# Rebalancing background modulation work, operand spilling and prefetch distance across the layer-0 MLP and the odd projection

A Trainium2 kernel in Tile, reviewed for correctness before it was run.

## The reference

~~~python
import jax, jax.numpy as jnp
from jax import lax
import numpy as np
D_MODEL = 1024
BATCH = 1
SEQ = 1024
DEPTH = 2
GRID_W = 64
CTX_LEN = 256
EPS = 1e-6
MLA_HEADS = 8
MLA_NOPE = 64
MLA_ROPE = 32
MLA_V = 64
MLA_Q_RANK = 384
MLA_KV_RANK = 256
MLA_SCALE = (MLA_NOPE + MLA_ROPE) ** -0.5
ROPE_BASE = 10000.0
Q_BLOCK = 128
CM_CHUNK = 128
CM_GROUPS = 4
CM_GROUP_DIM = 128
CM_WIDTH = CM_GROUPS * CM_GROUP_DIM
GLA_HEADS = 4
GLA_DK = 128
GLA_DV = 256
GLA_GATE_RANK = 16
GLA_TAU = 16.0
GLA_CHUNK = 64
D_FF = 4 * D_MODEL
E_Q = MLA_Q_RANK
E_KV = E_Q + MLA_KV_RANK
E_R = E_KV + MLA_ROPE
E_U = E_R + CM_WIDTH
EVEN_IN = E_U + CM_WIDTH
EVEN_MIX = MLA_HEADS * MLA_V + CM_WIDTH
O_K = GLA_HEADS * GLA_DK
O_V = O_K + GLA_HEADS * GLA_DV
O_ZF = O_V + GLA_GATE_RANK
O_ZB = O_ZF + GLA_GATE_RANK
O_Q = O_ZB + GLA_HEADS * GLA_DK
ODD_MIX = GLA_HEADS * GLA_DV
ODD_IN = O_Q + ODD_MIX
N_EVEN = (DEPTH + 1) // 2
N_ODD = DEPTH // 2
kernel_name = "hybrid_mla_chunkmlp_gla_dit"
F32 = jnp.float32
def rmsnorm(x, g):
    xf = x.astype(F32)
    y = xf * lax.rsqrt(jnp.mean(xf * xf, axis=-1, keepdims=True) + EPS)
    return (y * g.astype(F32)).astype(x.dtype)
def modulate(h, shift, scale):
    return h * (1.0 + scale) + shift
def axial_rope_tables(length):
    rows = length // GRID_W
    r = jnp.repeat(jnp.arange(rows, dtype=F32), GRID_W)
    col = jnp.tile(jnp.arange(GRID_W, dtype=F32), rows)
    half = MLA_ROPE // 2
    inv = ROPE_BASE ** (-jnp.arange(0, half, 2, dtype=F32) / half)
    ang_r = r[:, None] * inv
    ang_c = col[:, None] * inv
    ang = jnp.concatenate([ang_r, ang_r, ang_c, ang_c], axis=-1)
    return jnp.cos(ang), jnp.sin(ang)
def apply_axial_rope(x, cos, sin):
    xs = x.reshape(x.shape[:-1] + (2, 2, MLA_ROPE // 4))
    rot = jnp.stack([-xs[..., 1, :], xs[..., 0, :]], axis=-2).reshape(x.shape)
    return (x.astype(F32) * cos + rot.astype(F32) * sin).astype(x.dtype)
def mla_kv(ckv_raw, kr_raw, kv_norm, w_ukv, cos, sin):
    ckv = rmsnorm(ckv_raw, kv_norm)
    kv = (ckv @ w_ukv).reshape(ckv.shape[:-1] + (MLA_HEADS, MLA_NOPE + MLA_V))
    k_rope = kr_raw if cos is None else apply_axial_rope(kr_raw, cos, sin)
    return kv[..., :MLA_NOPE], k_rope, kv[..., MLA_NOPE:]
def mla_q(cq_raw, q_norm, w_uq, cos, sin):
    q = (rmsnorm(cq_raw, q_norm) @ w_uq).reshape(cq_raw.shape[:-1] + (MLA_HEADS, MLA_NOPE + MLA_ROPE))
    q_nope, q_rope = q[..., :MLA_NOPE], q[..., MLA_NOPE:]
    if cos is not None:
        q_rope = apply_axial_rope(q_rope, cos[:, None, :], sin[:, None, :])
    return q_nope, q_rope
def mla_attend(q_nope, q_rope, k_nope, k_rope, v):
    s = (jnp.einsum('bqhd,bkhd->bhqk', q_nope, k_nope, preferred_element_type=F32)
         + jnp.einsum('bqhd,bkd->bhqk', q_rope, k_rope, preferred_element_type=F32)) * MLA_SCALE
    p = jax.nn.softmax(s, axis=-1).astype(v.dtype)
    return jnp.einsum('bhqk,bkhd->bqhd', p, v)
def mla_attend_blocks(q_nope, q_rope, k_nope, k_rope, v):
    B, L = q_nope.shape[:2]
    nb = L // Q_BLOCK
    qn = q_nope.reshape(B, nb, Q_BLOCK, MLA_HEADS, MLA_NOPE).transpose(1, 0, 2, 3, 4)
    qr = q_rope.reshape(B, nb, Q_BLOCK, MLA_HEADS, MLA_ROPE).transpose(1, 0, 2, 3, 4)
    out = lax.map(lambda qs: mla_attend(qs[0], qs[1], k_nope, k_rope, v), (qn, qr))
    return out.transpose(1, 0, 2, 3, 4).reshape(B, L, MLA_HEADS, MLA_V)
def chunk_mlp(u_raw, v_raw, v_norm, ws, bs):
    B, L = u_raw.shape[:2]
    n = L // CM_CHUNK
    u = jax.nn.gelu(u_raw)
    v = jax.nn.gelu(v_raw).reshape(B, n, CM_CHUNK, CM_GROUPS, CM_GROUP_DIM)
    v = rmsnorm(v, v_norm)
    v = jnp.einsum('gts,bnsgc->bntgc', ws, v) + bs.T[:, :, None]
    return u * v.reshape(B, L, CM_WIDTH)
def even_mixer(hl, hc, w_in, q_norm, w_uq, kv_norm, w_ukv, cm_norm, cm_ws, cm_bs, w_out, cos, sin, need_ctx):
    B, L = hl.shape[:2]
    pl = hl @ w_in
    if need_ctx:
        pc = hc @ w_in
        kvc = pc[..., E_Q:E_R]
    else:
        kvc = hc @ w_in[:, E_Q:E_R]
    kc_n, kc_r, vc = mla_kv(kvc[..., :MLA_KV_RANK], kvc[..., MLA_KV_RANK:], kv_norm, w_ukv, None, None)
    kl_n, kl_r, vl = mla_kv(pl[..., E_Q:E_KV], pl[..., E_KV:E_R], kv_norm, w_ukv, cos, sin)
    ql_n, ql_r = mla_q(pl[..., :E_Q], q_norm, w_uq, cos, sin)
    k_n = jnp.concatenate([kl_n, kc_n], axis=1)
    k_r = jnp.concatenate([kl_r, kc_r], axis=1)
    v_all = jnp.concatenate([vl, vc], axis=1)
    al = mla_attend_blocks(ql_n, ql_r, k_n, k_r, v_all)
    ml = chunk_mlp(pl[..., E_R:E_U], pl[..., E_U:], cm_norm, cm_ws, cm_bs)
    yl = jnp.concatenate([al.reshape(B, L, MLA_HEADS * MLA_V), ml], axis=-1) @ w_out
    yc = None
    if need_ctx:
        qc_n, qc_r = mla_q(pc[..., :E_Q], q_norm, w_uq, None, None)
        ac = mla_attend(qc_n, qc_r, kc_n, kc_r, vc)
        mc = chunk_mlp(pc[..., E_R:E_U], pc[..., E_U:], cm_norm, cm_ws, cm_bs)
        Lc = hc.shape[1]
        yc = jnp.concatenate([ac.reshape(B, Lc, MLA_HEADS * MLA_V), mc], axis=-1) @ w_out
    return yl, yc
def gla_log_decay(z, w_up, b):
    g = (z @ w_up + b).astype(F32)
    return (jax.nn.log_sigmoid(g) / GLA_TAU).reshape(z.shape[:2] + (GLA_HEADS, GLA_DK))
def gla_chunked(q, k, v, logd, s0):
    B, L = q.shape[:2]
    n = L // GLA_CHUNK
    def blk(t):
        return t.reshape(B, n, GLA_CHUNK, GLA_HEADS, t.shape[-1]).transpose(1, 0, 3, 2, 4)
    qb, kb, vb, gb = blk(q), blk(k), blk(v), blk(logd)
    bcum = jnp.cumsum(gb, axis=3)
    blast = bcum[..., -1:, :]
    q_t = qb * jnp.exp(bcum)
    k_t = kb * jnp.exp(-bcum)
    k_end = kb * jnp.exp(blast - bcum)
    mask = jnp.tril(jnp.ones((GLA_CHUNK, GLA_CHUNK), dtype=bool))
    a = jnp.where(mask, jnp.einsum('nbhtd,nbhsd->nbhts', q_t, k_t), 0.0)
    o_intra = jnp.einsum('nbhts,nbhsv->nbhtv', a, vb)
    decay = jnp.exp(blast[..., 0, :])
    def step(s, xs):
        qt, ke, vv, dc = xs
        o = jnp.einsum('bhtd,bhdv->bhtv', qt, s)
        s = dc[..., None] * s + jnp.einsum('bhtd,bhtv->bhdv', ke, vv)
        return s, o
    s_fin, o_inter = lax.scan(step, s0, (q_t, k_end, vb, decay))
    o = (o_intra + o_inter).transpose(1, 0, 3, 2, 4).reshape(B, L, GLA_HEADS, GLA_DV)
    return o, s_fin
def gla_final_state(k, v, logd):
    bcum = jnp.cumsum(logd, axis=1)
    kw = k * jnp.exp(bcum[:, -1:] - bcum)
    return jnp.einsum('blhd,blhv->bhdv', kw, v)
def gla_output(o, r_raw, o_norm, w_out, dtype):
    B, L = o.shape[:2]
    o = rmsnorm(o, o_norm).astype(dtype)
    r = jax.nn.silu(r_raw).reshape(B, L, GLA_HEADS, GLA_DV)
    return (o * r).reshape(B, L, ODD_MIX) @ w_out
def odd_mixer(hl, hc, w_in, w_gf, b_gf, w_gb, b_gb, o_norm, w_out, need_ctx):
    flip = lambda t: jnp.flip(t, axis=1)
    def state_inputs(p):
        shp = p.shape[:2]
        k = p[..., :O_K].reshape(shp + (GLA_HEADS, GLA_DK)).astype(F32)
        v = p[..., O_K:O_V].reshape(shp + (GLA_HEADS, GLA_DV)).astype(F32)
        return k, v, gla_log_decay(p[..., O_V:O_ZF], w_gf, b_gf), gla_log_decay(p[..., O_ZF:O_ZB], w_gb, b_gb)
    def query(p):
        return p[..., O_ZB:O_Q].reshape(p.shape[:2] + (GLA_HEADS, GLA_DK)).astype(F32) * (GLA_DK ** -0.5)
    B = hl.shape[0]
    pl = hl @ w_in
    pc = hc @ (w_in if need_ctx else w_in[:, :O_ZB])
    kc, vc, fc, bc = state_inputs(pc)
    yc = None
    if need_ctx:
        qc = query(pc)
        s0 = jnp.zeros((B, GLA_HEADS, GLA_DK, GLA_DV), F32)
        oc_f, s_f = gla_chunked(qc, kc, vc, fc, s0)
        oc_b, s_b = gla_chunked(flip(qc), flip(kc), flip(vc), flip(bc), s0)
        yc = gla_output(oc_f + flip(oc_b), pc[..., O_Q:], o_norm, w_out, hc.dtype)
    else:
        s_f = gla_final_state(kc, vc, fc)
        s_b = gla_final_state(flip(kc), flip(vc), flip(bc))
    kl, vl, fl, bl = state_inputs(pl)
    ql = query(pl)
    ol_f, _ = gla_chunked(ql, kl, vl, fl, s_f)
    ol_b, _ = gla_chunked(flip(ql), flip(kl), flip(vl), flip(bl), s_b)
    yl = gla_output(ol_f + flip(ol_b), pl[..., O_Q:], o_norm, w_out, hl.dtype)
    return yl, yc
def sqrelu_mlp(h, w1, w2):
    return jnp.square(jax.nn.relu(h @ w1)) @ w2
def setup_inputs(seed: int = 0) -> dict:
    key = jax.random.key(seed)
    ks = iter(jax.random.split(key, 40))
    D = D_MODEL
    def nrm(shape, scale):
        return jax.random.normal(next(ks), shape, F32) * scale
    return {
        "x": nrm((BATCH, SEQ, D), 1.0),
        "c": nrm((BATCH, D), 1.0),
        "ctx": nrm((BATCH, CTX_LEN, D), 1.0),
        "c_ctx": nrm((D,), 1.0),
        "ada_w": nrm((DEPTH, D, 6 * D), 0.5 * D ** -0.5),
        "ada_b": nrm((DEPTH, 6 * D), 0.02),
        "norm1_g": 1.0 + nrm((DEPTH, D), 0.02),
        "norm2_g": 1.0 + nrm((DEPTH, D), 0.02),
        "mlp_w1": nrm((DEPTH, D, D_FF), D ** -0.5),
        "mlp_w2": nrm((DEPTH, D_FF, D), D_FF ** -0.5),
        "ev_w_in": nrm((N_EVEN, D, EVEN_IN), D ** -0.5),
        "ev_q_norm": 1.0 + nrm((N_EVEN, MLA_Q_RANK), 0.02),
        "ev_w_uq": nrm((N_EVEN, MLA_Q_RANK, MLA_HEADS * (MLA_NOPE + MLA_ROPE)), MLA_Q_RANK ** -0.5),
        "ev_kv_norm": 1.0 + nrm((N_EVEN, MLA_KV_RANK), 0.02),
        "ev_w_ukv": nrm((N_EVEN, MLA_KV_RANK, MLA_HEADS * (MLA_NOPE + MLA_V)), MLA_KV_RANK ** -0.5),
        "ev_cm_norm": 1.0 + nrm((N_EVEN, CM_GROUP_DIM), 0.02),
        "ev_cm_ws": nrm((N_EVEN, CM_GROUPS, CM_CHUNK, CM_CHUNK), CM_CHUNK ** -0.5),
        "ev_cm_bs": 1.0 + nrm((N_EVEN, CM_GROUPS, CM_CHUNK), 0.02),
        "ev_w_out": nrm((N_EVEN, EVEN_MIX, D), EVEN_MIX ** -0.5),
        "od_w_in": nrm((N_ODD, D, ODD_IN), D ** -0.5),
        "od_w_gf": nrm((N_ODD, GLA_GATE_RANK, GLA_HEADS * GLA_DK), GLA_GATE_RANK ** -0.5),
        "od_b_gf": nrm((N_ODD, GLA_HEADS * GLA_DK), 0.02),
        "od_w_gb": nrm((N_ODD, GLA_GATE_RANK, GLA_HEADS * GLA_DK), GLA_GATE_RANK ** -0.5),
        "od_b_gb": nrm((N_ODD, GLA_HEADS * GLA_DK), 0.02),
        "od_o_norm": 1.0 + nrm((N_ODD, GLA_DV), 0.02),
        "od_w_out": nrm((N_ODD, ODD_MIX, D), ODD_MIX ** -0.5),
        "final_g": 1.0 + nrm((D,), 0.02),
    }
def reference(x, c, ctx, c_ctx, ada_w, ada_b, norm1_g, norm2_g, mlp_w1, mlp_w2,
              ev_w_in, ev_q_norm, ev_w_uq, ev_kv_norm, ev_w_ukv, ev_cm_norm, ev_cm_ws, ev_cm_bs, ev_w_out,
              od_w_in, od_w_gf, od_b_gf, od_w_gb, od_b_gb, od_o_norm, od_w_out, final_g):
    L = x.shape[1]
    cos, sin = axial_rope_tables(L)
    sc = jax.nn.silu(c)
    scc = jax.nn.silu(c_ctx)
    xl, xc = x, ctx
    for i in range(DEPTH):
        need_ctx = i < DEPTH - 1
        ml = [m[:, None, :] for m in jnp.split(sc @ ada_w[i] + ada_b[i], 6, axis=-1)]
        mc = jnp.split(scc @ ada_w[i] + ada_b[i], 6, axis=-1)
        hl = modulate(rmsnorm(xl, norm1_g[i]), ml[0], ml[1])
        hc = modulate(rmsnorm(xc, norm1_g[i]), mc[0], mc[1])
        if i % 2 == 0:
            j = i // 2
            yl, yc = even_mixer(hl, hc, ev_w_in[j], ev_q_norm[j], ev_w_uq[j], ev_kv_norm[j], ev_w_ukv[j],
                                ev_cm_norm[j], ev_cm_ws[j], ev_cm_bs[j], ev_w_out[j], cos, sin, need_ctx)
        else:
            j = i // 2
            yl, yc = odd_mixer(hl, hc, od_w_in[j], od_w_gf[j], od_b_gf[j], od_w_gb[j], od_b_gb[j],
                               od_o_norm[j], od_w_out[j], need_ctx)
        xl = xl + ml[2] * yl
        xl = xl + ml[5] * sqrelu_mlp(modulate(rmsnorm(xl, norm2_g[i]), ml[3], ml[4]), mlp_w1[i], mlp_w2[i])
        if need_ctx:
            xc = xc + mc[2] * yc
            xc = xc + mc[5] * sqrelu_mlp(modulate(rmsnorm(xc, norm2_g[i]), mc[3], mc[4]), mlp_w1[i], mlp_w2[i])
    return rmsnorm(xl, final_g)
_first_inputs = setup_inputs
def setup_inputs(seed=0):
    import zlib
    import numpy as np
    out = dict(_first_inputs(seed))
    spreads = {}
    factors = {'ctx': 3.671,
     'c_ctx': 3.188,
     'norm1_g': 6.294,
     'norm2_g': 4.453,
     'ev_q_norm': 8.0,
     'ev_w_uq': 3.469,
     'ev_kv_norm': 8.0,
     'ev_cm_norm': 8.0,
     'ev_cm_bs': 21.442,
     'od_b_gf': 32.533,
     'od_b_gb': 31.05,
     'od_o_norm': 33.441,
     'final_g': 7.73}
    for name, (base, spread) in spreads.items():
        noise = np.random.default_rng([zlib.crc32(name.encode()), seed]).standard_normal(out[name].shape)
        drawn = base * np.exp(spread * noise) if base else spread * noise
        out[name] = __import__('jax').numpy.asarray(drawn.astype(out[name].dtype))
    for name, factor in factors.items():
        out[name] = (out[name] * factor).astype(out[name].dtype)
    return out
_drawn_inputs = setup_inputs
def setup_inputs(seed=0):
    import zlib
    import numpy as np
    out = dict(_drawn_inputs(seed))
    spreads = {}
    factors = {'norm2_g': 3.287,
     'ev_cm_norm': 4.343,
     'od_o_norm': 25.624,
     'final_g': 21.45,
     'ev_q_norm': 3.508,
     'ev_kv_norm': 3.634,
     'ev_cm_bs': 2.861}
    for name, (base, spread) in spreads.items():
        noise = np.random.default_rng([zlib.crc32(name.encode()), seed]).standard_normal(out[name].shape)
        drawn = base * np.exp(spread * noise) if base else spread * noise
        out[name] = __import__('jax').numpy.asarray(drawn.astype(out[name].dtype))
    for name, factor in factors.items():
        out[name] = (out[name] * factor).astype(out[name].dtype)
    return out
~~~

## The kernel before

This version passed the check below.

Parts that the change does not touch are left out, as marked.

~~~python
from contextlib import ExitStack
import concourse.bass as bass
import concourse.tile as tile
from concourse import mybir
from concourse.masks import make_identity
from concourse._compat import with_exitstack
F32 = mybir.dt.float32
F32R = mybir.dt.float32r
U8 = mybir.dt.uint8
AF = mybir.ActivationFunctionType
ALU = mybir.AluOpType
AX = mybir.AxisListType
P = 128
D = 1024
ND = D // P
SEQ = 1024
CTX = 256
TOK = SEQ + CTX
EPS = 1e-6
TCS = ((0, 512), (512, 512), (1024, 256))
HEADS = 8
MLA_SCALE = 96.0 ** -0.5
NFF = 32
GH = 4
TAU_INV = 1.0 / 16.0
DK_SCALE = 128.0 ** -0.5
V_N1, V_N2, V_ADAB = 0, 16, 32
V_QN = V_ADAB + 2 * 48
V_KVN = V_QN + 3
V_CM = V_KVN + 2
V_BGF = V_CM + 1
V_BGB = V_BGF + 4
V_ON = V_BGB + 4
V_FG = V_ON + 2
NV = V_FG + 8
NSLOT, NTMP = 43, 9
ORDER = "taxataxtcxtawytcawwywyww"
VPRE, VSIDE = (8, 9, 0, 1, 2, 3), ((4, 5), (6, 7))
CATS = (0, 7, 0, 0)
CATS0 = 2
PREP, TAIL = "135789abcd", "6789abcd"
AHEAD = (3, 8)
EP, OPI = (2, 5), (0, 1)
COMBOS = ("11", "21", "22", "T1", "T2", "T3", "T4")
STEPS = (("A11", "11", "b"), ("A12", "21", "a"), ("S2", "T2", "b"), ("S1", "T1", "c"), ("S3", "T3", "b"),
         ("S4", "22", "c"), ("A22", "T4", "b"))
STEPS2 = tuple(STEPS[i] for i in (0, 1, 3, 2, 4, 6, 5))
LAST = {"a": "A12", "b": "A22", "c": "S4"}
HID = {"11": (0, 0), "T4": (0, 1), "22": (1, 0), "T2": (1, 1), "T1": (2, 0), "T3": (2, 1), "21": (3, 0), "12": (3, 1)}
READS = {"A11": (0, 0), "A12": (0, 0), "S2": (1, 0), "S1": (1, 1), "S3": (1, 1), "S4": (1, 0), "A22": (0, 1)}
FINAL = {(0, 0): "A12", (0, 1): "A22", (1, 0): "S4", (1, 1): "S3"}
PLAIN, EARLY = 2, 4
class Later:
# ... lines 54 to 57 left out
    def tick(self):
# ... lines 59 to 62 left out
        for e in ready:
            e[1]()
    def flush(self):
        while self.q:
            self.tick()
# ... lines 68 to 90 left out
):
    nc = tc.nc
    uid = [0]
    def nm(s):
        uid[0] += 1
        return f"{s}{uid[0]}"
    cst = ctx.enter_context(tc.tile_pool(name="cst", bufs=1))
    sp = ctx.enter_context(tc.tile_pool(name="slots", bufs=NSLOT))
    tp = ctx.enter_context(tc.tile_pool(name="temps", bufs=NTMP))
    sm = ctx.enter_context(tc.tile_pool(name="small", bufs=8))
    dr = ctx.enter_context(tc.tile_pool(name="scratch", bufs=1, space=bass.MemoryType.DRAM))
    raws = ctx.enter_context(tc.tile_pool(name="raws", bufs=3))
    banks = ctx.enter_context(tc.tile_pool(name="banks", bufs=8, space=bass.MemoryType.PSUM))
    def const(shape, dt=F32, n="c"):
        n = nm(n)
        return cst.tile(shape, dt, name=n, tag=n)
    def slot(shape, dt=F32, n="s"):
        return sp.tile([P] + shape, dt, name=nm(n), tag="s")
    def tmp(shape, dt=F32, n="t"):
        return tp.tile([P] + shape, dt, name=nm(n), tag="t")
    def small(w, n="m"):
        return sm.tile([P, w], F32, name=nm(n), tag="m%d" % w)
    def bank(shape, n="b"):
        return banks.tile([P] + shape, F32, name=nm(n), tag="b")
    def f(ap):
        return ap.bitcast(F32)
    cat = dr.tile([8, P, TOK], F32, name="cat", tag="cat")
    xsp = dr.tile([ND, P, SEQ], F32, name="xsp", tag="xsp")
    vsp = dr.tile([GH, 10, P, 256], F32, name="vsp", tag="vsp")
    rsp = dr.tile([8, P, SEQ], F32, name="rsp", tag="rsp")
    gsp = dr.tile([GH, 2, P, TOK], F32, name="gsp", tag="gsp")
    bsp = dr.tile([8, P, 2, 512], F32, name="bsp", tag="bsp")
    csp = dr.tile([NFF, P, 256], F32, name="csp", tag="csp")
    cxsp = dr.tile([ND, P, 256], F32, name="cxsp", tag="cxsp")
    hsp = dr.tile([NFF // 2, 8, P, 512], F32, name="hsp", tag="hsp")
    def rounded(eng, dst, src):
        if eng is nc.scalar:
            eng.copy(dst, src)
        else:
            eng.tensor_scalar(dst, src, 1.0, 1.0, op0=ALU.mult, op1=ALU.mult)
    def split(dst, src, hi=None, lo=None):
        rounded(hi or nc.scalar, dst[0], src)
        (lo or nc.vector).tensor_sub(dst[1], src, f(dst[0]))
    def split_w(raw, n=1024, hi=None, lo=None):
        w = slot([n], F32R, n="whi"), slot([n], F32R, n="wlo")
        split(w, raw, hi, lo)
        return w
    def load_w(src, n=1024):
        raw = raws.tile([P, n], F32, name=nm("raw"), tag="raw")
        nc.sync.dma_start(raw, src)
        return split_w(raw, n, lo=W.lo)
    class Pipe:
        def __init__(self, srcs):
            self.srcs, self.raw, self.ws, self.n = srcs, {}, {}, 0
        def load(self, b):
            if b < len(self.srcs):
                self.raw[b] = raws.tile([P, 1024], F32, name=nm("raw"), tag="raw")
                s = self.srcs[b]
                nc.sync.dma_start(self.raw[b] if len(s.shape) == 2 else
                                  self.raw[b].rearrange("p (b c) -> p b c", c=512), s)
        def high(self, b):
            if b < len(self.srcs):
                self.ws[b] = slot([1024], F32R, n="whi"), slot([1024], F32R, n="wlo")
                rounded(nc.scalar, self.ws[b][0], self.raw[b])
        def low(self, b):
            if b < len(self.srcs):
                hi, lo = self.ws[b]
                nc.vector.tensor_sub(lo, self.raw.pop(b), f(hi))
        def begin(self):
            for b in range(3):
                self.load(b)
            self.high(0)
            self.high(1)
            self.low(0)
        def take(self):
            n, self.n = self.n, self.n + 1
            self.high(n + 2)
            self.low(n + 1)
            self.load(n + 3)
            return self.ws.pop(n)
    class Weights:
        def __init__(self, depth=2):
            self.todo, self.got, self.depth = [], [], depth
            self.lo = nc.vector
        def add(self, *thunks):
            self.todo += thunks
        def fill(self, n):
            while self.todo and len(self.got) < n:
                self.got.append(self.todo.pop(0)())
        def take(self, depth=None):
            self.fill(1 + (self.depth if depth is None else depth))
            return self.got.pop(0)
    def mm3(ps, a, b, start, stop, more=False):
        (ah, al), (bh, bl) = a, b
# ... lines 185 to 187 left out
    def gemm_k(outs, h, ks=range(ND), nk=ND):
        for k in ks:
            cs = slice(k * P, (k + 1) * P)
            for ps, (hi, lo) in outs:
                mm3(ps, (hi[:, cs], lo[:, cs]), h[k], k == 0, k == nk - 1)
    def gemm(ps, w, h, nk=ND):
        gemm_k([(ps, w)], h, range(nk), nk)
    def sumsq(acc, xa, n, add=None):
# ... lines 196 to 198 left out
        else:
            sq = tmp([n], n="sq")
            nc.scalar.activation(sq, xa, AF.Square)
            (add or nc.vector).tensor_add(acc, acc, sq)
        return acc
    def rstd_begin(acc, n, dim):
# ... lines 205 to 240 left out
    def norm_hi(x, y, ab, d, dst, n):
        a, b = ab
        t = tmp([n], n="xn")
        nc.vector.scalar_tensor_tensor(t, x, a[:, d:d + 1], y, op0=ALU.mult, op1=ALU.mult)
        nc.scalar.activation(dst[0], t, AF.Identity, bias=b[:, d:d + 1])
        def lo():
# ... lines 247 to 252 left out
    def load_x(src, t0, n):
# ... lines 254 to 256 left out
        for d in range(0, ND, per):
            t = slot([per, n], n="x")
            nc.sync.dma_start(t, src[d:d + per, :, t0:t0 + n].rearrange("d p t -> p d t"))
            out += [t[:, i] for i in range(per)]
            out.tiles.append(t)
        return out
    mods = {}
    def mod(l, part, w):
        if (l, part, w) not in mods:
            mods[l, part, w] = const([P, ND], n="mod")
        return mods[l, part, w]
    def ada_tile(l, part, d):
        t = slot([D], n="ada")
        nc.sync.dma_start(t, adaT[l, part * ND + d])
        return t
    def ada_dot(t, l, part, w, d):
        j = slot([D], n="adaj")
        nc.gpsimd.tensor_mul(j, t, sc[w])
        nc.scalar.activation(j, j, AF.Copy, accum_out=mod(l, part, w)[:, d:d + 1])
    def ada_end(l, part, w, d0=0, d1=ND):
        m = mod(l, part, w)[:, d0:d1]
        c0 = V_ADAB + l * 48 + part * ND
        nc.vector.tensor_add(m, m, vec[:, c0 + d0:c0 + d1])
        if part in (1, 4):
            g0 = (V_N1 if part == 1 else V_N2) + l * ND
            nc.vector.scalar_tensor_tensor(m, m, 1.0, vec[:, g0 + d0:g0 + d1], op0=ALU.add, op1=ALU.mult)
    def ada_reduce(t, l, part, w, d):
        j = slot([D], n="adaj")
        nc.vector.tensor_tensor_reduce(j, t, sc[w], scale=1.0, scalar=0.0, op0=ALU.mult, op1=ALU.add,
                                       accum_out=mod(l, part, w)[:, d:d + 1])
    def ada(l, part, which):
        for d in range(ND):
            t = ada_tile(l, part, d)
            for w in which:
                (ada_dot if w == which[-1] else ada_reduce)(t, l, part, w, d)
            t = None
            yield
        for w in which:
            ada_end(l, part, w)
    def ada_paced(items):
        for l, part, which in items:
            for d in range(ND):
                t = raws.tile([P, D], F32, name=nm("ada"), tag="raw")
                nc.sync.dma_start(t, adaT[l, part * ND + d])
                for w in which:
                    yield
                    j = t if w == which[-1] else slot([D], n="adaj")
                    nc.vector.tensor_tensor_reduce(j, t, sc[w], scale=1.0, scalar=0.0, op0=ALU.mult, op1=ALU.add,
                                                   accum_out=mod(l, part, w)[:, d:d + 1])
                t = None
            for w in which:
                ada_end(l, part, w)
    def run(gen, n=None):
        for _ in gen:
            if n is not None:
                n -= 1
                if n <= 0:
                    return
    def chain(*gens):
        for g in gens:
            yield from g
    sc = []
    def condition(i):
        t = slot([D], n="sc")
        nc.sync.dma_start(t, cvec[i:i + 1, :].to_broadcast([P, D]))
        sc.append(t)
        return lambda: nc.scalar.activation(t, t, AF.Silu)
    vec = const([P, NV], n="vec")
    nc.sync.dma_start(vec, vecs)
    ones = const([P, 256], n="ones")
    nc.vector.memset(ones, 1.0)
# ... lines 328 to 332 left out
    def k_weights(j):
        raw = tmp([256], n="wkr")
        nc.sync.dma_start(raw, ev_ukvk[j])
        wk[j] = tmp([2, 256], F32R, n="wk")
        split((wk[j][:, 0], wk[j][:, 1]), raw)
    def q_weights(h):
        raw = tmp([384], n="wqr")
        nc.sync.dma_start(raw, ev_uq[h])
        wq[h] = slot([2, 384], F32R, n="wq")
        split((wq[h][:, 0], wq[h][:, 1]), raw)
    def even_proj():
        later = Later()
# ... lines 345 to 410 left out
        SP, PE, ACT = mybir.EngineType.SP, mybir.EngineType.PE, mybir.EngineType.Activation
# ... lines 412 to 618 left out
    def attention(lat, later, bg, wv, tail):
        ckvs, cqs = lat
        KT = []
# ... lines 622 to 666 left out
        V = {}
# ... lines 668 to 692 left out
        class Unit:
# ... lines 694 to 709 left out
            def score(self):
                n = self.nk
                self.m = sm.tile([P, 2, n], F32, name=nm("mx"), tag="mx")
# ... lines 713 to 731 left out
            def soft(self):
                pc = tmp([2, 256], n="pc")
                n = self.nk
                for b in range(2):
                    pl = None
                    if n > 1:
                        pl = raws.tile([P, 1024], F32, name=nm("p"), tag="raw") if b == 0 else slot([1024], n="p")
# ... lines 739 to 816 left out
        LAG = 2
# ... lines 818 to 877 left out
    def out_proj(tcs, kts, gate, xsrc, order, ab, hs, load, bg, rest, held, pace=0, late=(), beside=None):
# ... lines 879 to 887 left out
        def block(w, d, i):
# ... lines 889 to 907 left out
            x = xs[i][d]
            nc.vector.scalar_tensor_tensor(x, ps, gate[i][:, d:d + 1], x, op0=ALU.mult, op1=ALU.add)
            accs[i] = sumsq(accs[i], x, n)
        if beside:
            ws = []
            for d in range(ND):
                ws.append(W.take())
                if d == 0:
                    fetch()
                block(ws[d], d, order[0])
                if d == 2:
                    run(load)
            hs[order[0]] = None
            for d in range(ND):
                block(ws[d], d, order[1])
                ws[d] = None
                beside(norm, d)
            hs[order[1]] = None
            return norm
        for d in range(ND - 2):
            w = W.take()
            if d == 0 and not pace:
                fetch()
            for i in order:
# ... lines 932 to 935 left out
        run(bg)
        ws = [W.take(), W.take()]
        for o, i in enumerate(order):
            for e in range(2):
                block(ws[e], ND - 2 + e, i)
                if o > 0:
                    (norm.end if e else norm.begin)(order[o - 1])
                if o > 1:
                    norm.apply(order[0], 4 * (e + 1))
            hs[i] = None
        return norm
    def first_gemm(norm, order, ws, out, mid):
        last = order[-1]
        for o, i in enumerate(order):
            n = norm.tcs[i][1]
            pss = [bank([512])[:, :n] for _ in ws]
            for k in range(ND):
                norm.apply(i, k + 1)
                if o == 0 and k == 4:
                    norm.begin(last)
                if o == 0 and k == 7:
                    norm.end(last)
                gemm_k(list(zip(pss, ws)), norm.hs[i], [k])
            if o + 1 < len(order):
                norm.apply(order[o + 1], AHEAD[norm.tcs[order[o + 1]][1] < 512])
            if o == 0:
                W.lo = nc.gpsimd
                mid()
                W.lo = nc.vector
            for j, ps in enumerate(pss):
                out(j, i, ps)
        return norm.hs
    class FastMlp:
        NP, GP = NFF // 2, 4
        def __init__(self, l, plain, early, bg=iter(())):
            self.l, self.plain, self.early, self.bg = l, plain, early, bg
            self.low = None
            self.B = {c: [None] * 4 for c in (*COMBOS, "12")}
            self.ts, self.hids = {}, {}
            self.raw, self.sums, self.ops, self.owed = {}, {}, {}, []
        def split(self, dst, src):
            rounded(nc.scalar, dst[0], src)
            self.flush()
            self.low = lambda: nc.vector.tensor_sub(dst[1], src, f(dst[0]))
        def flush(self):
            if self.low:
                self.low()
# ... lines 983 to 988 left out
        def scaled(self, i, k):
            j, e = k % 4, k // 4
            if (i, j) not in self.ts:
                self.ts[i, j] = slot([2, 512], n="t")
            a = self.norm.ab[0][0]
            nc.vector.scalar_tensor_tensor(self.ts[i, j][:, e], self.xs[i][k], a[:, k:k + 1], self.norm.y[i],
                                           op0=ALU.mult, op1=ALU.mult)
        def shifted(self, c, k):
            b = self.norm.ab[0][1][:, k:k + 1]
            t = self.ts[int(c[1]) - 1, k % 4][:, k // 4]
            hi, lo = self.operand(c, k % 4)
            nc.scalar.activation(hi, t, AF.Identity, bias=b)
            self.flush()
            self.low = lambda: nc.vector.scalar_tensor_tensor(lo, t, b, f(hi), op0=ALU.add, op1=ALU.subtract)
            if self.plain:
                self.flush()
        def half(self, k):
            self.scaled(0, k)
            self.shifted(("11", "21")[k // 4], k)
            if self.plain:
                nc.gpsimd.dma_start(bsp[k], f(self.made_last))
        def again(self, c):
            for j in range(4):
                self.operand(c, j)
                nc.sync.dma_start(f(self.made_last), bsp[4 * (c == "21") + j])
        def spill(self, i):
            t0, n = TCS[i]
            for j, t in enumerate(self.xs[i].tiles):
                nc.sync.dma_start(xsp[2 * j:2 * j + 2, :, t0:t0 + n].rearrange("d p t -> p d t"), t)
        def combine(self, c, j):
            b2 = self.norm.ab[0][1][:, j + 4:j + 5]
            (t11, t21), (t12, t22) = [[self.ts[i, j][:, e] if (i, j) in self.ts else None for e in range(2)] for i in range(2)]
            v = nc.vector
            if c == "T1":
# ... lines 1023 to 1025 left out
            elif c == "T2":
                v.scalar_tensor_tensor(t11, t22, b2, self.T.pop(j), op0=ALU.add, op1=ALU.subtract)
                self.split(self.operand(c, j), t11)
            elif c == "T3":
# ... lines 1030 to 1049 left out
        def product(self, ps, w, c, start):
            self.flush()
            for j in range(4):
                cs = slice(j * P, (j + 1) * P)
                mm3(ps, (w[0][:, cs], w[1][:, cs]), self.B[c][j], start and j == 0, j == 3, not start)
        class Hidden:
            def __init__(self, p, light, owe=None):
# ... lines 1057 to 1131 left out
        def load_pair(self, p):
            for e in range(2):
                self.raw[p, e] = (raws.tile([P, 1024], F32, name=nm("raw"), tag="raw") if e == 0
# ... lines 1135 to 1155 left out
        def begin(self):
# ... lines 1157 to 1159 left out
            def take():
                nonlocal left
                left -= 1
                return W.take(min(left, 2))
            def plain(p, c, w):
                ps = bank([512])
                for e in range(2):
# ... lines 1167 to 1215 left out
            self.B["11"] = self.B["21"] = None
            beside(plain(0, "12", ws[0, 0]), *make("T22", "T23", "T30"))
            beside(plain(0, "22", ws[0, 1]), *make("T31", "T32", "T33"))
            del ws[0, 0], ws[0, 1], self.ts[1, 0], self.ts[1, 1], self.ts[1, 2], self.ts[1, 3]
            beside(plain(1, "12", ws[1, 0]), sums, *own("S2", "S1"), *make("T40", "T41"))
            beside(plain(1, "22", ws[1, 1]), *own("S3"), *make("T42", "T43"), *own("S4", "A22"))
            del ws, self.B["12"]
        def first(self, nearly):
            NP = self.NP
            steps = [(p, c) for p in range(self.plain, NP) for c, _, _ in STEPS
                     if p >= self.early or c in ("S1", "S2", "S3", "S4", "A22")]
            todo, n = [], 0
            for p in range(self.plain, NP):
                mine = [c for q, c in steps if q == p]
                if p == self.early and p:
                    for c in ("11", "21"):
                        self.B[c] = [None] * 4
                        todo.append((n - 7, lambda c=c: self.again(c)))
                if p == 0:
                    todo += [(k - 3.5, lambda c=c: self.prepare(0, c)) for k, c in enumerate(mine) if k > 2]
                elif p > self.plain:
                    todo.append((n - 8, lambda p=p: self.load_pair(p)))
                    for k, c in enumerate(("S1", "S2", "S3", "S4")):
                        todo.append((n - 5 + k / 4, lambda p=p, c=c: self.add_up(p, c)))
                    for k, c in enumerate(mine):
                        todo.append((n - 3.5 + k, lambda p=p, c=c: self.prepare(p, c)))
                n += len(mine)
            todo.sort(key=lambda t: t[0])
            held, last = {}, self.late
            self.late = None
            for n, (p, c) in enumerate(steps):
                while todo and todo[0][0] <= n:
                    todo.pop(0)[1]()
                if len(steps) - n in nearly:
                    nearly[len(steps) - n]()
                _, b, o = STEPS[[s[0] for s in STEPS].index(c)]
                new = o not in held
                if new:
                    held[o] = bank([512])
                self.product(held[o], self.ops.pop((p, c)), b, new)
                if last:
                    last()
                if n * 4 % 7 < 4:
                    run(self.bg, 1)
                last = lambda p=p, c=c, ps=held[o]: self.took(p, c, ps)
                if n + 7 >= len(steps):
                    self.B[b] = None
                if LAST[o] == c:
                    del held[o]
            last()
            run(self.bg)
            self.pay()
        def load_rows(self, c, e):
            for p in range(c * self.GP, (c + 1) * self.GP):
                self.raw[p, e] = slot([1024], n="raw")
                nc.sync.dma_start(self.raw[p, e], w2[self.l, 2 * p + e])
        def rows(self, p, c):
            return self.raw[p, int(c[2]) - 1][:, (int(c[1]) - 1) * 512:int(c[1]) * 512]
        def weight(self, p, c):
            v, r = nc.vector, lambda c: self.rows(p, c)
# ... lines 1276 to 1288 left out
        def fetch(self, c, s):
            k, e = HID[STEPS2[s][1]]
            out = []
            for q in range(2):
                p0 = c * self.GP + 2 * q
                r = slot([2, 512], n="hr")
                nc.sync.dma_start(r, hsp[p0:p0 + 2, 2 * k + e].rearrange("q p t -> p q t"))
                out += [r[:, 0], r[:, 1]]
            return out
        def made(self, c, s, hr, j):
            both = []
            for n, a in (("W", self.weight(c * self.GP + j, STEPS2[s][0])), ("B", hr[j])):
# ... lines 1301 to 1304 left out
            def lows():
                for hi, lo, a in both:
                    nc.vector.tensor_sub(lo, a, f(hi))
            return [t[:2] for t in both], lows
        def run(self, *args):
            order = ExitStack()
            EN = mybir.EngineType
# ... lines 1312 to 1315 left out
        def operands(self):
# ... lines 1317 to 1327 left out
            self.spill(1)
            self.norm.xs = self.xs = None
            for c in ("T2", "T3", "T4"):
                for j in range(4):
                    self.combine(c, j)
                    if c == "T3":
                        del self.ts[1, j]
                    yield
            yield
            self.load_pair(0)
            yield
            self.flush()
            for c in ("S1", "S2", "S3", "S4"):
                self.add_up(0, c)
                yield
            for c in ("A11", "A12", "S2"):
                self.prepare(0, c)
                yield
        def context_in(self):
            norm = self.norm
            self.late, self.T = None, {}
            for j, t in enumerate(norm.xs[2].tiles):
                nc.sync.dma_start(cxsp[4 * j:4 * j + 4].rearrange("d p t -> p d t"), t)
            self.xs = norm.xs
            b = norm.ab[0][1]
# ... lines 1353 to 1356 left out
            def act(b, ps):
# ... lines 1358 to 1362 left out
                if b % 4 == 3:
                    nc.gpsimd.dma_start(csp[b - 3:b + 1].rearrange("b p t -> p b t"), self.c)
                    self.c = None
            for b in range(NFF):
                w = self.pipes[0].take()
                ps = bank([512])[:, :256]
                gemm(ps, w, norm.hs[2])
                w = None
                if b < 2:
                    (norm.end if b else norm.begin)(1)
                run(ops, 1 if b < NFF - 3 else 3)
                if late:
                    late()
                late = lambda b=b, ps=ps: act(b, ps)
            run(ops)
            late()
            self.flush()
            norm.hs[2] = None
        def fetch_context(self, b):
            t = slot([4, 256], n="hc")
            nc.sync.dma_start(t, csp[b:b + 4].rearrange("b p t -> p b t"))
            return t
        def context_out(self, gate, after, x):
            after.xs[2] = x
            self.c = self.t = None
            fetch = self.fetch_context
            def made(b):
                if b % 4 == 0:
                    self.t = self.u
                if b % 4 == 1:
                    self.u = fetch((b + 3) % NFF)
                if b % 2 == 0:
                    self.c = slot([2, 2, 256], F32R, n="B")
                o = self.c[:, b % 2, 0], self.c[:, b % 2, 1]
                split(o, self.t[:, b % 4])
                return o
            h = made(0)
            n = 0
            for m in range(2):
                pss = [bank([512])[:, :256] for _ in range(4)]
                for b in range(NFF):
                    if b % 2 == 0:
                        w = self.pipes[1].take()
                    cs = (b % 2) * 512
                    for g in range(4):
                        ds = slice(cs + g * P, cs + (g + 1) * P)
                        mm3(pss[g], (w[0][:, ds], w[1][:, ds]), h, b == 0, b == NFF - 1)
                    if n in (2, 4, 6, 8):
                        (after.end if n % 4 == 0 else after.begin)((n - 2) // 4)
                    if b % 2:
                        w = None
                    n += 1
                    if n < 2 * NFF:
                        h = made(b + 1 if b + 1 < NFF else 0)
                    if n >= 12 and n % 3 == 0:
                        k = (n - 12) // 3
                        after.apply(k % 2, min(k // 2 + 1, ND))
                for g in range(4):
                    d = 4 * m + g
                    nc.vector.scalar_tensor_tensor(x[d], pss[g], gate[2][:, d:d + 1], x[d], op0=ALU.mult, op1=ALU.add)
                    after.accs[2] = sumsq(after.accs[2], x[d], 256)
            self.c = self.t = self.u = None
            return after
        def all(self, gate, parts, done, ab=None):
            NP, GP = self.NP, self.GP
            jobs = [(c, s) for c in range(NP // GP) for s in range(7)]
            hrs, ready = {}, {}
            if self.plain:
                self.begin()
            else:
# ... lines 1433 to 1436 left out
            def high(n, j):
                if n < len(jobs):
                    ops, lows[n, j] = self.made(*jobs[n], hrs[n], j)
                    ready.setdefault(n, []).append(ops)
            def low(n, j):
                if n < len(jobs):
                    lows.pop((n, j))()
            self.first({7: lambda: fetch(0), 6: lambda: self.load_rows(0, 0), 4: lambda: high(0, 0),
                        3: lambda: (high(0, 1), low(0, 0), self.load_rows(0, 1), fetch(1)),
# ... lines 1446 to 1448 left out
            xs = [load_x(xsp, *TCS[i]) for i in range(2)]
            if self.plain:
                accs = [None] * len(parts)
                after = Norm([[x[:, q[1]:q[2]] for x in xs[q[0]]] for q in parts], accs,
# ... lines 1453 to 1456 left out
            held = {}
            def add(n, g, lo, hi, ps):
                c, s = jobs[n]
                name = STEPS2[s][0]
                i, m = READS[name]
                d = 4 * m + g
                x = xs[i][d][:, lo:hi]
                nc.vector.scalar_tensor_tensor(x, ps, gate[i][:, d:d + 1], x, op0=ALU.mult, op1=ALU.add)
                if c == NP // GP - 1:
# ... lines 1466 to 1527 left out
    def gla_prep(ks, qs):
        H = {}
# ... lines 1530 to 1577 left out
    def gla(prep, H, mixed, tail):
# ... lines 1579 to 1586 left out
        def heavy(hd):
            h = H.pop(hd)
            V = h["V"]
# ... lines 1590 to 1629 left out
            S = [[slot([4, 256], n="S") for _ in range(2)] for _ in range(2)]
# ... lines 1631 to 1665 left out
            small_rstd(y, ss, 256)
            def scale(i):
                for j in range(4):
                    nc.vector.tensor_scalar_mul(o_sb[i][:, j], o_sb[i][:, j], y[:, i * 4 + j:i * 4 + j + 1])
# ... lines 1670 to 1708 left out
    def odd_proj(norm, order):
# ... lines 1710 to 1712 left out
        xs = norm.xs
        def put(dst, hd, i, ps, act, scale=1.0):
            n = TCS[i][1]
            per = 1024 // n
# ... lines 1717 to 1724 left out
        def out(j, i, ps):
# ... lines 1726 to 1730 left out
            zs[i] = z
        ws = [W.take(0), W.take(0)]
        hs = first_gemm(norm, order, ws, out, lambda: W.fill(1))
        ws = None
        for i in range(2):
            t0, n = TCS[i]
            for j, t in enumerate(xs[i].tiles):
                nc.sync.dma_start(xsp[2 * j:2 * j + 2, :, t0:t0 + n].rearrange("d p t -> p d t"), t)
        xs[:] = []
        wgr = slot([2, 512], n="wgr")
        nc.vector.memset(wgr, 0.0)
        for d in range(2):
            for r in range(3):
                nc.sync.dma_start(wgr[r * 32 + d * 16:r * 32 + d * 16 + 16, d], od_wg[d])
        wg = slot([2, 512], F32R, n="wg")
        nc.scalar.copy(wg[0:96], wgr[0:96])
        nc.vector.tensor_sub(wg[32:64], wgr[32:64], f(wg[32:64]))
        def gates():
            for hd in range(GH):
                for d in range(2):
                    b0 = (V_BGF, V_BGB)[d] + hd
                    bcol = vec[:, b0:b0 + 1]
                    for i, (t0, n) in enumerate(TCS):
# ... lines 1754 to 1758 left out
                        nc.scalar.activation(l, ps, AF.Abs, bias=bcol)
                        nc.scalar.activation(l, l, AF.Exp, scale=-1.0)
                        nc.scalar.activation(l, l, AF.Ln, bias=1.0)
                        g = tmp([n], n="ls")
                        nc.vector.tensor_scalar(g, ps, bcol, 0.0, op0=ALU.add, op1=ALU.min)
                        nc.vector.tensor_sub(g, g, l)
                        st = -1 if d else 1
                        w = P if i < 2 else CTX
                        c = tmp([n], n="cum")
                        for b in range(0, n, w):
                            nc.vector.tensor_tensor_scan(c[:, b:b + w][:, ::st], ones[:, :w], g[:, b:b + w][:, ::st],
                                                         0.0, op0=ALU.mult, op1=ALU.add)
                        nc.gpsimd.dma_start(gsp[hd, d, :, t0:t0 + n], c)
                        yield
        jobs = [(ks, hd, TCS, 1.0) for hd in range(1, 4)] + [(qs, hd, TCS[:2], DK_SCALE) for hd in range(4)]
        for dst, hd, tcs, scale in jobs:
            w = W.take()
            for i, (t0, n) in enumerate(tcs):
                ps = bank([512])[:, :n]
                gemm(ps, w, hs[i])
                put(dst, hd, i, ps, (hd + i) % 2, scale)
        bg2 = gates()
        for qt in range(4):
            wv = [W.take(1), W.take(1)]
            for b in range(10):
                i, o = divmod(b, 4)
                ps = bank([512])[:, :256]
                for k in range(ND):
                    hh, hl = hs[i][k]
                    bs = slice(o * P, (o + 1) * P)
                    cs = slice((k % 4) * 256, (k % 4) * 256 + 256)
                    wk = wv[k // 4]
                    mm3(ps, (hh[:, bs], hl[:, bs]), (wk[0][:, cs], wk[1][:, cs]), k == 0, k == ND - 1)
                if o == 0:
# ... lines 1793 to 1821 left out
    W = Weights()
# ... lines 1823 to 1829 left out
    load = load_mixed(TCS, kts, O3, mixed, (3,))
    att = attention(*even_proj(), load)
    next(att)
    sc.clear()
    next(att)
    both = lambda l, p: [mod(l, p, w) for w in (0, 0, 1)]
    mods2 = lambda l, p: list(zip(both(l, p + 1), both(l, p)))
    def mods34():
        condition(0)()
        condition(1)()
        yield from chain(*(ada(0, p, (0, 1)) for p in range(2, 6) if p not in EP))
    norm = out_proj(TCS, kts, both(0, 2), xT, O3, mods2(0, 3), mixed, load, mods34(), att, 3, 2, (3,))
    fast = FastMlp(0, 0, 0, ada_paced([(1, p, (0, 1) if p < 2 else (0,)) for p in range(6)]))
    fast.norm = norm
    fast.pipes = (Pipe([w1[0, b] for b in range(NFF)]),
                  Pipe([w2[0, b:b + 2, :, m * 512:m * 512 + 512].rearrange("b p c -> p b c")
                        for m in range(2) for b in range(0, NFF, 2)]))
    fast.pipes[0].begin()
    norm = fast.run(both(0, 5), [(0, 0, 512), (1, 0, 512)], None, mods2(1, 0))
    pre = odd_proj(norm, (0, 1, 2))
    mixed, kts = [[None] * ND for _ in O2], tuple(range(ND))
    load = load_mixed(TCS[:2], kts, O2, mixed, (), tuple(range(6, ND)))
    rest = gla(*pre, mixed, load)
    fast = FastMlp(1, PLAIN, EARLY)
    norm = out_proj(TCS[:2], kts, both(1, 2), xsp, O2, mods2(1, 3), mixed, load, iter(()), rest, ND - 2, beside=fast.beside)
    outs = {}
    def finish(norm, i, d):
# ... lines 1857 to 1860 left out
        t, x, g = outs[i], norm.xs[i][d], vec[:, V_FG + d:V_FG + d + 1]
        nc.vector.scalar_tensor_tensor(t[:, d % 2], x, g, norm.y[i], op0=ALU.mult, op1=ALU.mult)
        if d % 2:
            nc.sync.dma_start(outT[(d - 1) * P:(d + 1) * P, t0:t1].rearrange("(d p) t -> p d t", p=P), t)
    norm = fast.run(both(1, 5), [(0, 0, 512), (1, 0, 256), (1, 256, 512)], finish)
    norm.begin(2)
    for d in range(ND):
# ... lines 1868 to 1871 left out
def _rope_tables(np):
    inv = np.float32(10000.0) ** (-np.arange(0, 16, 2, dtype=np.float32) / np.float32(16))
    r = np.repeat(np.arange(16, dtype=np.float32), 64)
    c = np.tile(np.arange(64, dtype=np.float32), 16)
# ... lines 1876 to 1931 left out
_ORDER = ["xT", "cvec", "adaT", "vecs", "w1", "w2", "ev_wu", "ev_win", "ev_uq", "ev_ukvk", "ev_ukvv", "cm_wsT", "cm_bs",
          "ev_wout", "od_win", "od_wg", "od_wout", "rope"]
def kernel(**inputs):
# ... lines 1935 to 1942 left out
    for name in _ORDER:
        a = _np.ascontiguousarray(laid[name])
        arrays[f"in_{name}"] = a
        args.append(nc.dram_tensor(f"in_{name}", a.shape, _mybir.dt.from_np(a.dtype), kind="ExternalInput").ap())
    args.append(nc.dram_tensor("outT", (D, SEQ), F32, kind="ExternalOutput").ap())
# ... lines 1948 to 1952 left out
~~~

## The change

The change trims SBUF slot pressure and vector-engine work in the layer-0 fast MLP. The "21" operand is spilled to DRAM and fetched again shortly before use, low weight halves are allocated only when made, and the paced modulation reductions run in place on raw tiles. Layer 1's modulation parts 4 and 5 move into the odd projection's K/Q jobs. The context half of the MLP now prepares its hidden operands two blocks ahead, and the last tile's norm in `first_gemm` starts and ends later.

~~~diff
--- before.py
+++ after.py
@@ -149,14 +149,14 @@
                 nc.sync.dma_start(self.raw[b] if len(s.shape) == 2 else
                                   self.raw[b].rearrange("p (b c) -> p b c", c=512), s)
         def high(self, b):
             if b < len(self.srcs):
-                self.ws[b] = slot([1024], F32R, n="whi"), slot([1024], F32R, n="wlo")
+                self.ws[b] = [slot([1024], F32R, n="whi")]
                 rounded(nc.scalar, self.ws[b][0], self.raw[b])
         def low(self, b):
             if b < len(self.srcs):
-                hi, lo = self.ws[b]
-                nc.vector.tensor_sub(lo, self.raw.pop(b), f(hi))
+                self.ws[b].append(slot([1024], F32R, n="wlo"))
+                nc.vector.tensor_sub(self.ws[b][1], self.raw.pop(b), f(self.ws[b][0]))
         def begin(self):
             for b in range(3):
                 self.load(b)
             self.high(0)
@@ -287,24 +287,23 @@
     def ada(l, part, which):
         for d in range(ND):
             t = ada_tile(l, part, d)
             for w in which:
-                (ada_dot if w == which[-1] else ada_reduce)(t, l, part, w, d)
+                (ada_dot if w == which[-1] and l == 0 else ada_reduce)(t, l, part, w, d)
             t = None
             yield
         for w in which:
             ada_end(l, part, w)
     def ada_paced(items):
         for l, part, which in items:
             for d in range(ND):
-                t = raws.tile([P, D], F32, name=nm("ada"), tag="raw")
-                nc.sync.dma_start(t, adaT[l, part * ND + d])
                 for w in which:
+                    t = raws.tile([P, D], F32, name=nm("ada"), tag="raw")
+                    nc.sync.dma_start(t, adaT[l, part * ND + d])
                     yield
-                    j = t if w == which[-1] else slot([D], n="adaj")
-                    nc.vector.tensor_tensor_reduce(j, t, sc[w], scale=1.0, scalar=0.0, op0=ALU.mult, op1=ALU.add,
+                    nc.vector.tensor_tensor_reduce(t, t, sc[w], scale=1.0, scalar=0.0, op0=ALU.mult, op1=ALU.add,
                                                    accum_out=mod(l, part, w)[:, d:d + 1])
-                t = None
+                    t = None
             for w in which:
                 ada_end(l, part, w)
     def run(gen, n=None):
         for _ in gen:
@@ -950,11 +949,11 @@
             n = norm.tcs[i][1]
             pss = [bank([512])[:, :n] for _ in ws]
             for k in range(ND):
                 norm.apply(i, k + 1)
-                if o == 0 and k == 4:
+                if o == 0 and k == 7:
                     norm.begin(last)
-                if o == 0 and k == 7:
+                if o == 1 and k == 3:
                     norm.end(last)
                 gemm_k(list(zip(pss, ws)), norm.hs[i], [k])
             if o + 1 < len(order):
                 norm.apply(order[o + 1], AHEAD[norm.tcs[order[o + 1]][1] < 512])
@@ -1004,10 +1003,13 @@
                 self.flush()
         def half(self, k):
             self.scaled(0, k)
             self.shifted(("11", "21")[k // 4], k)
-            if self.plain:
+            if self.plain or k >= 4:
+                self.flush()
                 nc.gpsimd.dma_start(bsp[k], f(self.made_last))
+            if not self.plain and k >= 4:
+                self.B["21"][k - 4] = None
         def again(self, c):
             for j in range(4):
                 self.operand(c, j)
                 nc.sync.dma_start(f(self.made_last), bsp[4 * (c == "21") + j])
@@ -1254,9 +1256,9 @@
                     held[o] = bank([512])
                 self.product(held[o], self.ops.pop((p, c)), b, new)
                 if last:
                     last()
-                if n * 4 % 7 < 4:
+                if n % 2 == 0:
                     run(self.bg, 1)
                 last = lambda p=p, c=c, ps=held[o]: self.took(p, c, ps)
                 if n + 7 >= len(steps):
                     self.B[b] = None
@@ -1336,8 +1338,9 @@
             yield
             self.load_pair(0)
             yield
             self.flush()
+            self.again("21")
             for c in ("S1", "S2", "S3", "S4"):
                 self.add_up(0, c)
                 yield
             for c in ("A11", "A12", "S2"):
@@ -1395,26 +1398,28 @@
                     self.c = slot([2, 2, 256], F32R, n="B")
                 o = self.c[:, b % 2, 0], self.c[:, b % 2, 1]
                 split(o, self.t[:, b % 4])
                 return o
-            h = made(0)
+            todo = [b for _ in range(2) for b in range(NFF)]
+            ready = [made(todo.pop(0)), made(todo.pop(0))]
             n = 0
             for m in range(2):
                 pss = [bank([512])[:, :256] for _ in range(4)]
                 for b in range(NFF):
                     if b % 2 == 0:
                         w = self.pipes[1].take()
                     cs = (b % 2) * 512
+                    h = ready.pop(0)
                     for g in range(4):
                         ds = slice(cs + g * P, cs + (g + 1) * P)
                         mm3(pss[g], (w[0][:, ds], w[1][:, ds]), h, b == 0, b == NFF - 1)
+                    if todo:
+                        ready.append(made(todo.pop(0)))
                     if n in (2, 4, 6, 8):
                         (after.end if n % 4 == 0 else after.begin)((n - 2) // 4)
                     if b % 2:
                         w = None
                     n += 1
-                    if n < 2 * NFF:
-                        h = made(b + 1 if b + 1 < NFF else 0)
                     if n >= 12 and n % 3 == 0:
                         k = (n - 12) // 3
                         after.apply(k % 2, min(k // 2 + 1, ND))
                 for g in range(4):
@@ -1770,14 +1775,17 @@
                                                          0.0, op0=ALU.mult, op1=ALU.add)
                         nc.gpsimd.dma_start(gsp[hd, d, :, t0:t0 + n], c)
                         yield
         jobs = [(ks, hd, TCS, 1.0) for hd in range(1, 4)] + [(qs, hd, TCS[:2], DK_SCALE) for hd in range(4)]
+        bg3 = chain(ada(1, 4, (0,)), ada(1, 5, (0,)))
         for dst, hd, tcs, scale in jobs:
             w = W.take()
             for i, (t0, n) in enumerate(tcs):
                 ps = bank([512])[:, :n]
                 gemm(ps, w, hs[i])
                 put(dst, hd, i, ps, (hd + i) % 2, scale)
+                run(bg3, 1)
+        run(bg3)
         bg2 = gates()
         for qt in range(4):
             wv = [W.take(1), W.take(1)]
             for b in range(10):
@@ -1838,9 +1846,9 @@
         condition(0)()
         condition(1)()
         yield from chain(*(ada(0, p, (0, 1)) for p in range(2, 6) if p not in EP))
     norm = out_proj(TCS, kts, both(0, 2), xT, O3, mods2(0, 3), mixed, load, mods34(), att, 3, 2, (3,))
-    fast = FastMlp(0, 0, 0, ada_paced([(1, p, (0, 1) if p < 2 else (0,)) for p in range(6)]))
+    fast = FastMlp(0, 0, 0, ada_paced([(1, p, (0, 1) if p < 2 else (0,)) for p in range(4)]))
     fast.norm = norm
     fast.pipes = (Pipe([w1[0, b] for b in range(NFF)]),
                   Pipe([w2[0, b:b + 2, :, m * 512:m * 512 + 512].rearrange("b p c -> p b c")
                         for m in range(2) for b in range(0, NFF, 2)]))
~~~

## The check

The check is the build for the chip, then a run in the instruction-level simulator with its race detector on. The run must end, and the outputs must be finite and agree with the reference within bounds. The ways it can end:

A. it passes
B. a data race: two accesses to the same memory (SBUF, PSUM or DRAM) that nothing orders, a PSUM bank conflict among them
C. a semaphore race: a wait that different increments can meet, or an increment or clear that is not ordered with a wait and can change what the wait sees
D. deadlock or hang: instructions wait on each other for ever, whether the build finds the cycle, the simulator stops, or the run times out
E. NaN or inf turns up in an output or on the way
F. wrong values: finite, but they differ from the reference by more than the check allows
G. a read of memory that was never written or still holds another tile's data, or an access out of bounds
H. the build refuses the kernel: no space, an operand or instruction that the hardware rules do not allow, or a check of the builder such as low-precision accumulation
I. the chip stops the program with an error

## The review, before the run

**Modulation split (least trusted).** `ada_paced` now covers `range(4)`, and `bg3 = chain(ada(1, 4, (0,)), ada(1, 5, (0,)))` does the rest.
- `bg3` yields 16 times. The jobs call `run(bg3, 1)` 3·3 + 4·2 = 17 times, so the 17th call reaches the last `ada_end`, and `run(bg3)` is a backstop.
- Parts 4 and 5 are first read through `mods2(1, 3)` and `both(1, 5)`, both traced after `odd_proj`.
- `sc[0]` must survive until then. The visible `sc.clear()` precedes `mods34`, which appends both tiles again, and no later clear is visible. A hidden one would raise an index error at build.
- The longer use of `sc[0]` could also hold a slot through the second half of the layer-0 MLP. This matters only if Tile was freeing it early.

**Slots in the K/Q jobs.** `ada_tile` and `ada_reduce` need two slots, both dropped before the yield. Inside the `i` loop three weight sets are live, six slots. The next `w = W.take()` can already reach four sets, eight slots, while the matmuls on the old `w` are unfinished. 6 + 2 does not exceed that peak.

**Paced reductions.** Parts 0 and 1 give 2·8·2 = 32 yields and parts 2 and 3 give 16, so 48 in total. `n % 2 == 0` over 112 steps gives 56 runs, and `run(self.bg)` still closes the generator. Each `t` is reloaded per `w`, so the in-place product destroys nothing needed later.

**Operand "21".** `half(k)` for k ≥ 4 calls `self.flush()` before `nc.gpsimd.dma_start(bsp[k], f(self.made_last))`, so the low half is written before the DMA reads it.
- `again("21")` reads `bsp[4 + j]`, the same rows with the same [P, 2, 512] shape. Tile orders the accesses to the DRAM tile.
- The DMA into an F32R tile through `f(...)` is the route layer 1 already uses.
- The layer-1 path sets `self.B["21"] = None` before making T22 to T43, so those combinations do not need it. The first consumer, product A12, comes after `operands` has refilled it.
- After the refill, live slots match the old version.

**`Pipe`.** `ws[b]` becomes a list, and every visible consumer unpacks or indexes it. `low(0)` runs in `begin` and `low(n + 1)` in `take`, so both halves exist before `pop(n)`. A tile takes its slot at first write, so the delayed `lo` allocation barely alters the real schedule.

**`context_out` look-ahead.** `todo` holds 64 entries, 2 are made up front, and one is made per iteration while any remain. Iteration t pops entry t and makes t + 2.
- The sequence of `made` calls is unchanged, so `self.t` and `self.u` still turn over correctly, including the wrap through `fetch(0)` at b = 29.
- `ready` and `h` hold views of their tiles. Two `c` tiles, two context tiles and five weight slots can now coincide: nine slots against eight before.
- With 10 for `xs`, 16 for `hs`, up to 2 for `sc` and four for the two weight sets already in `W.got`, the estimate is 41 of 43.

**`first_gemm`.** With order (0, 1, 2), `begin(2)` runs at o = 0, k = 7 and `end(2)` at o = 1, k = 3. `apply(2, 8)` follows only after o = 1. A two-entry order would break, but the visible call passes three. The norm's PSUM bank overlaps two old and two new accumulators, about five of the eight banks the Trainium skill's PSUM page gives.

**Numerics.** `ada_reduce` is the same multiply-and-sum. The matmul operands and their order are unchanged.

The remaining doubt is slot pressure from `sc` and the longer look-ahead, plus code not shown.

Chances: A 66%, B 3%, C 1%, D 13%, E 2%, F 4%, G 4%, H 6%, I 1%.

Forecast: A.

## The result

The version passed the check. It also gave the right result on a Trainium2 chip.

## Which parts matter

Each of these was run through the same check:

- the change without its part at lines 153 to 158 (from `self.ws[b] = slot([1024], F32R, n="whi"), slot([1024], F32R, n="wlo")`) of the kernel before: passed the check
- the change without its part at lines 291 to 956 (from `(ada_dot if w == which[-1] else ada_reduce)(t, l, part, w, d)`) of the kernel before: passed the check
- the change without its part at lines 1008 to 1258 (from `if self.plain:`) of the kernel before: produced NaN or inf ("NonfiniteError: bsp_80 has 131072 nan elements, 100%")

## Why

**The "21" operand's spill to `bsp`, given that `again("21")` reads it back, is the part that a run shows to be needed.** In layer 0 `plain` is 0, so the old `if self.plain:` never wrote `bsp`. The new `if self.plain or k >= 4:` writes rows 4 to 7, and `self.again("21")` in `operands` reads `bsp[4 + j]`, the same four rows. Tile orders the GpSimd-queue write and the Sync-queue read because both touch the DRAM tile `bsp`.

The run without the part at lines 1008 to 1258 restores the old `half` but keeps the `again("21")` call. It fails with "NonfiniteError: bsp_80 has 131072 nan elements, 100%". One row of `bsp` is 128·2·512 = 131072 elements, so the count fits one whole row that nothing wrote. That part also restores the old pacing line, but pacing does not touch `bsp`.

**The pending low half.** For layer 0, `shifted` only queues the low-half write in `self.low`. The added `self.flush()` emits it before the DMA out. Without the flush, the DMA would be traced ahead of that write and copy a half-filled tile. Not run.

**The freed operand.** `self.B["21"][k - 4] = None` drops the tile after its spill. Among the seven products in `STEPS`, only A12 names "21". The refill in `operands` is traced before `first` begins, since `context_in` drains `ops` with `run(ops)`. Clearing without refilling would leave A12 no operand. Not run.

**Layer 1's modulation.** `ada_paced` keeps parts 0 to 3, which is 32 + 16 = 48 yields. The condition `n % 2 == 0` over 16·7 = 112 steps gives 56 calls. The 49th call reaches the last `ada_end`, and a bare `run(self.bg)` follows the loop.

Parts 4 and 5 come from `bg3`, with 16 yields. The seven jobs give 3·3 + 4·2 = 17 calls, so the last `ada_end` is reached, and `run(bg3)` guards the count. All this precedes `mods2(1, 3)` and `both(1, 5)`. Narrowing the range without adding `bg3` would leave those two vectors unwritten. Not run.

**In-place reductions.** `tensor_tensor_reduce(t, t, ...)` overwrites the raw tile. This is safe because the load now sits inside `for w in which`, giving every `w` a fresh copy. With the load and `t = None` left outside, the second `w` would multiply an already scaled tile. Not run.

**`first_gemm`.** `end(last)` moves to o = 1, k = 3. `apply(order[2], ...)` comes only after the o = 1 loop. Moving `end` to o = 2 would place it after that `apply`. Not run.

The run without lines 291 to 956 restores `ada_dot`, the shared load and the earlier norm points together. It passes, so the kernel is correct without these changes taken as a group.

**`Pipe`.** `begin` and earlier `take` calls have already run `high(n)` and `low(n)` by the time of `pop(n)`. The run without this part also passes, so the late allocation is not what lets the kernel fit.

**`context_out`.** The old and new code both make 64 `made` calls in the same order, so `self.t` and `self.u` turn over alike. Iteration t consumes entry t and then makes entry t + 2. `ready` keeps the older pair tile alive.

**Not settled.** No run removes `context_out`, `bg3` or the refill alone. The spill and the flush were only removed together. The exact slot margin is not shown.

## On a chip

The version also gave the right result on a Trainium2 chip, so correctness there is shown for that run. A place to check for a chip is the write of `bsp` by one DMA and its read by a later one: the Trainium skill's page "DMA: Bandwidth & Descriptors" says that a shared queue or engine does not order such a pair, and that the issuing engine should wait on the first DMA's completion semaphore. Tile supplies that wait here. Speed on the chip is not shown.

## The review in hindsight

The forecast of A was right. The deciding step was the trace of the "21" round trip: "`half(k)` for k ≥ 4 calls `self.flush()` before" the DMA, the rows written match the rows read, and the refill comes before A12. The run with that part left out confirms that correctness depends on the spill.

The yield counts of 48 against 56 and 16 against 17 also settled by arithmetic that both generators finish.

The review named the modulation split as least trusted; no run removes `bg3`, so that ranking is not tested. One real gap is that it did not point out that in layer 0 the `k >= 4` clause is the only writer of the rows `again` reads. That followed from `FastMlp(0, 0, 0, ...)` together with `if self.plain`.

Its remark that the late `lo` allocation "barely alters the real schedule" is not tested: the run without that part passed, which says nothing about the schedule. The slot total of 41 of 43 was offered as an estimate, and no run checks it.

## What to carry to other kernels

When a change spills a buffer and reloads it later, list every path that reaches the reload and find the write on the same path. Here layer 0 had no writer until one condition was widened, and restoring the old condition left a row unwritten, which the simulator reported as all NaN. When work is moved between paced generators, count the yields against the calls and look for an unconditional drain before the first reader.
